# A change to a kernel

A Trainium2 kernel in raw Bass for eight cores. Each change is traced through the code before it is run; then its result is given, and at the end why.

## The inputs

From the reference program:

~~~python
D_MODEL = 1024
BATCH = 8
SEQ = 2048
DEPTH = 1
HEAD_DIM = 64
ATTN_HEADS = 8
DILATION_GROUPS = ((128, 1), (512, 4), (2048, 16))
N_GROUPS = len(DILATION_GROUPS)
ATTN_WIDTH = ATTN_HEADS * HEAD_DIM
QKV_WIDTH = N_GROUPS * ATTN_WIDTH
BLOCK = 128
ROPE_THETA = 10000.0
NEG_INF = -1e30
SSM_GROUP = 16
SSM_GROUPS = 32
SSM_WIDTH = SSM_GROUP * SSM_GROUPS
SSM_STATE = 64
DT_MIN = 1e-3
DT_MAX = 1e-1
N_BRANCH = 2
IN_WIDTH = 3 * QKV_WIDTH + SSM_WIDTH + N_BRANCH * D_MODEL
D_FF = -(-(8 * D_MODEL) // (3 * 256)) * 256
DN_ALPHA = (2.0 * DEPTH) ** 0.25
DN_BETA = (8.0 * DEPTH) ** -0.25
LN_EPS = 1e-5
def setup_inputs(seed: int = 0) -> dict:
    key = jax.random.key(seed)
    ks = jax.random.split(key, 24)
    f32 = jnp.float32
    L = DEPTH
    def nrm(k, shape, scale):
        return jax.random.normal(k, shape, f32) * scale
    x = jax.random.normal(ks[0], (BATCH, SEQ, D_MODEL), f32)
    w_in = nrm(ks[1], (L, D_MODEL, IN_WIDTH), D_MODEL ** -0.5)
    b_gate = nrm(ks[2], (L, N_BRANCH, D_MODEL), 0.02)
    w_attn_br = nrm(ks[3], (L, ATTN_WIDTH, D_MODEL), ATTN_WIDTH ** -0.5)
    w_ssm_br = nrm(ks[4], (L, SSM_WIDTH, D_MODEL), SSM_WIDTH ** -0.5)
    w_out = nrm(ks[5], (L, D_MODEL, D_MODEL), DN_BETA * D_MODEL ** -0.5)
    ssm_a_re = -0.5 + nrm(ks[6], (L, SSM_GROUPS, SSM_STATE), 0.01)
    ssm_a_im = (math.pi * jnp.arange(SSM_STATE, dtype=f32))[None, None, :] + nrm(ks[7], (L, SSM_GROUPS, SSM_STATE), 0.01)
    ssm_log_dt = jax.random.uniform(ks[8], (L, SSM_GROUPS), f32, math.log(DT_MIN), math.log(DT_MAX))
    ssm_b_re = nrm(ks[9], (L, SSM_GROUPS, SSM_STATE, SSM_GROUP), (2 * SSM_GROUP) ** -0.5)
    ssm_b_im = nrm(ks[10], (L, SSM_GROUPS, SSM_STATE, SSM_GROUP), (2 * SSM_GROUP) ** -0.5)
    ssm_c_re = nrm(ks[11], (L, SSM_GROUPS, SSM_GROUP, SSM_STATE), SSM_STATE ** -0.5)
    ssm_c_im = nrm(ks[12], (L, SSM_GROUPS, SSM_GROUP, SSM_STATE), SSM_STATE ** -0.5)
    ssm_d = nrm(ks[13], (L, SSM_WIDTH), 1.0)
    w_glu = nrm(ks[14], (L, SSM_WIDTH, 2 * SSM_WIDTH), SSM_WIDTH ** -0.5)
    ln1_g = 1.0 + nrm(ks[15], (L, D_MODEL), 0.02)
    ln1_b = nrm(ks[16], (L, D_MODEL), 0.02)
    w_ff_gate = nrm(ks[17], (L, D_MODEL, D_FF), D_MODEL ** -0.5)
    w_ff_up = nrm(ks[18], (L, D_MODEL, D_FF), D_MODEL ** -0.5)
    w_ff_down = nrm(ks[19], (L, D_FF, D_MODEL), DN_BETA * D_FF ** -0.5)
    ln2_g = 1.0 + nrm(ks[20], (L, D_MODEL), 0.02)
    ln2_b = nrm(ks[21], (L, D_MODEL), 0.02)
    return {"x": x, "w_in": w_in, "b_gate": b_gate, "w_attn_br": w_attn_br,
            "w_ssm_br": w_ssm_br, "w_out": w_out, "ssm_a_re": ssm_a_re,
            "ssm_a_im": ssm_a_im, "ssm_log_dt": ssm_log_dt, "ssm_b_re": ssm_b_re,
            "ssm_b_im": ssm_b_im, "ssm_c_re": ssm_c_re, "ssm_c_im": ssm_c_im,
            "ssm_d": ssm_d, "w_glu": w_glu, "ln1_g": ln1_g, "ln1_b": ln1_b,
            "w_ff_gate": w_ff_gate, "w_ff_up": w_ff_up, "w_ff_down": w_ff_down,
            "ln2_g": ln2_g, "ln2_b": ln2_b}
~~~

## The kernel

This version passes the check below. Parts that the changes do not touch are left out, as marked.

~~~python
import math
from contextlib import ExitStack
import numpy as np
import concourse.bass as bass
import concourse.mybir as mybir
from concourse.bass_utils import run_bass_kernel_spmd
F32 = mybir.dt.float32
BF16 = mybir.dt.bfloat16
I32 = mybir.dt.int32
AF = mybir.ActivationFunctionType
ALU = mybir.AluOpType
S_LEN = 2048
D = 1024
NKT = 8
# ... lines 15 to 17 left out
DIL = (1, 4, 16)
# ... lines 19 to 22 left out
KROW = 31 * 16
# ... lines 24 to 26 left out
    half = 32
# ... lines 28 to 30 left out
    c["cosT"] = np.tile(np.cos(ang).astype(np.float32), (4, 1))
    c["sinT"] = np.tile(np.sin(ang).astype(np.float32), (4, 1))
# ... lines 33 to 38 left out
def build_program():
    nc = bass.Bass("TRN2", target_bir_lowering=False)
    def din(name, shape, dt=F32):
        return nc.dram_tensor(name, list(shape), dt, kind="ExternalInput").ap()
# ... lines 43 to 45 left out
    w_gate_d = din("w_gate", [8, 128, NKT, 2, 128])
# ... lines 47 to 54 left out
    w_glu_d = din("w_glu", [128, 4, 1024])
    w_ab_d = din("w_attn_br", [128, 4, 1024])
    w_sb_d = din("w_ssm_br", [128, 4, 1024])
    w_out_d = din("w_out", [128, 8, D])
    w_ff_d = din("w_ff", [11, 128, NKT, 2, 256])
    w_fd_d = din("w_ff_down", [128, 22, D])
# ... lines 61 to 64 left out
    gtb = nc.dram_tensor("gtb", [8, 128, NKT, 2, 128], BF16, kind="Internal").ap()
    ffb = nc.dram_tensor("ffb", [11, 128, NKT, 2, 256], BF16, kind="Internal").ap()
    brb = nc.dram_tensor("brb", [128, 20, 1024], BF16, kind="Internal").ap()
    fdb = nc.dram_tensor("fdb", [128, 22, D], BF16, kind="Internal").ap()
    kscr = nc.dram_tensor("kscr", [32, 16, KROW], BF16, kind="Internal").ap()
    def at(name, word, shape, dt):
        return nc.alloc_sbuf_tensor_at(name, list(shape), dt, offset=SBUF0 + 4 * word)
    class Arena:
        def __init__(self, word):
            self.word = word
        def take(self, name, shape, dt):
            n = 1
            for v in shape[1:]:
                n *= v
            t = at(name, self.word, shape, dt)
            self.word += n // 2 if dt == BF16 else n
            assert SBUF0 + 4 * self.word <= 229368, name
            return t
    fixed = Arena(0)
    xT = fixed.take("xT", [128, NKT, S_LEN], BF16)
    ident = fixed.take("ident", [128, 128], BF16)
    ssmc = fixed.take("ssmc", [128, SSMC_W + 6], F32)
    bgate = fixed.take("bgate", [128, 16], F32)
    RHO16 = fixed.take("RHO16", [128, 32], F32)
    TH16 = fixed.take("TH16", [128, 32], F32)
    A0 = fixed.word
    KP = ssmc[:, 0:17]
    CIDX = ssmc[:, 17:145]
    SGN = ssmc[:, 145:146]
    attnT = at("attnT", A0, [128, 4, 4, 512], BF16)
    YgT = at("YgT", A0 + 4096, [128, 4, 4, 512], BF16)
    ar = Arena(A0 + 4096)
# ... lines 97 to 141 stand in the diff
    Wab = at("Wab", A0 + 14336, [128, 4, 1024], BF16)
    Wsb = at("Wsb", A0 + 36352, [128, 4, 1024], BF16)
    Wo = at("Wo", A0 + 40448, [128, 8, 1024], BF16)
    MX = [at("MX%d" % i, A0 + o, [128, 8, 512], BF16) for i, o in enumerate((18432, 22016))]
    WG = [at("WG%d" % i, A0 + o, [128, NKT, 2, 128], BF16)
          for i, o in enumerate((9216, 10240, 11264, 38400, 39424, 20480))]
    NWG = 6
    GT = [[at("GT%d%d" % (i, b), A0 + 35328 + 512 * i + 256 * b, [128, 512], BF16) for b in range(2)] for i in range(2)]
    TM = [[at("TM%d%d" % (i, b), A0 + 33280 + 1024 * i + 512 * b, [128, 512], F32) for b in range(2)] for i in range(2)]
    LN1 = at("LN1", A0 + 24064, [128, 2, D], F32)
    HT1 = [at("HT1%d" % i, A0 + 26112 + 1024 * i, [128, D], F32) for i in range(4)]
# ... lines 153 to 166 left out
    PSALL = es.enter_context(nc.psum_tensor("ps", [128, 8, 512], F32))
    PS = [PSALL[:, i, :] for i in range(8)]
    def sem(name):
        return es.enter_context(nc.semaphore(name))
    def sems(name, n):
        return [sem("%s%d" % (name, i)) for i in range(n)]
    d_ident, d_ssmc, d_rope = sem("d_ident"), sem("d_ssmc"), sem("d_rope")
    d_xin = sems("d_xin", 8)
    d_wqkv = sems("d_wqkv", 2)
    d_wu, d_prm = sem("d_wu"), sem("d_prm")
    d_w1s, d_wds, d_uls, d_ks, d_es = sems("d_w1s", 2), sems("d_wds", 2), sems("d_uls", 4), sem("d_ks"), sems("d_es", 2)
# ... lines 178 to 184 stand in the diff
    g_vones = sem("g_vones")
    p_proj, v_rmul, v_q, g_q = sem("p_proj"), sem("v_rmul"), sem("v_q"), sem("g_q")
    p_v, a_vev = sem("p_v"), sem("a_vev")
    p_qk, a_exp, g_sel, p_pv, v_acc = sem("p_qk"), sem("a_exp"), sem("g_sel"), sem("p_pv"), sem("v_acc")
    a_nln, a_nexp, v_norm = sem("a_nln"), sem("a_nexp"), sem("v_norm")
    v_gen, a_gen = sem("v_gen"), sem("a_gen")
    p_u, a_uev, p_ul, a_ul = sem("p_u"), sem("a_uev"), sem("p_ul"), sem("a_ul")
    g_zero, p_w1, a_w1, p_km, a_km, a_wd = (sem("g_zero"), sem("p_w1"), sem("a_w1"),
                                                    sem("p_km"), sem("a_km"), sem("a_wd"))
    a_ec, g_hp0 = sem("a_ec"), sem("g_hp0")
    p_bu, a_sw, p_y, a_gel, p_yt = sem("p_bu"), sem("a_sw"), sem("p_y"), sem("a_gel"), sem("p_yt")
    p_glu, a_glu, v_ys = sem("p_glu"), sem("a_glu"), sem("v_ys")
    p_gate, a_gate, p_ba, p_bs, v_ma, v_ms, g_mx = (sem("p_gate"), sem("a_gate"), sem("p_ba"), sem("p_bs"),
                                                    sem("v_ma"), sem("v_ms"), sem("g_mx"))
    p_wo, v_res, v_st, a_sq, v_nb, a_ln, v_lg, g_lb = (sem("p_wo"), sem("v_res"), sem("v_st"), sem("a_sq"),
                                                       sem("v_nb"), sem("a_ln"), sem("v_lg"), sem("g_lb"))
    a_hb, p_ht, v_ht = sem("a_hb"), sem("p_ht"), sem("v_ht")
    p_ff, a_sg, v_at, p_dn = sem("p_ff"), sem("a_sg"), sem("v_at"), sem("p_dn")
    x_tiles = x_d.rearrange("(j p) d -> j p d", p=128)
    o_tiles = out_d.rearrange("(j p) d -> j p d", p=128)
    def key_blocks(it, blk):
        nb = S_LEN // (128 * DIL[it % 3])
        return ([blk - 1] if blk % nb else []) + [blk]
    n_masks = {}
    count = 0
    for it in range(6):
# ... lines 211 to 216 stand in the diff
    def chunks(t, n):
        return t.rearrange("p (k c) -> p k c", k=n)
    V = {}
    def dve_program(e):
        dve_prepare(e)
# ... lines 222 to 283 stand in the diff
        return ins.then_inc(v_gen, 1)
    def own(e):
        if k[0]:
            e.wait_ge(v_gen, k[0])
# ... lines 288 to 312 left out
    def dve_prepare(e):
# ... lines 314 to 323 left out
        kb = KP.rearrange("p (o k) -> p o k", o=1).to_broadcast([128, 32, 17])
# ... lines 325 to 391 left out
    def phases(e, q, step):
        ec = ECB[q % 2]
        if step == 0:
            if q >= 2:
                e.wait_ge(d_es[q % 2], 16)
            tt(e, ec[:, 1, :].rearrange("p (g c) -> p g c", g=8),
               CIDX.rearrange("p (o c) -> p o c", o=1).to_broadcast([128, 8, 128]),
               over_cols(TH16[:, 8 * q:8 * q + 8], 128), ALU.mult)
        elif step == 1:
            cp(e, ec[:, 0, :].bitcast(I32), ec[:, 1, :])
        elif step == 2:
            cp(e, ec[:, 0, :], ec[:, 0, :].bitcast(I32))
        else:
            tt(e, ec[:, 1, :], ec[:, 1, :], ec[:, 0, :], ALU.subtract)
            magnitude(e, ec[:, 0, :], ec[:, 1, :])
            V["turn", q] = k[0]
    def states_scan(e, q):
        ec, es2 = EQ[q % 2][:, 0, :], EQ[q % 2][:, 1, :]
# ... lines 410 to 426 left out
    def states_out(e, q):
        ec, es2 = EQ[q % 2][:, 0, :], EQ[q % 2][:, 1, :]
# ... lines 429 to 431 left out
        if q:
            e.wait_ge(p_y, 4 * q)
        tt(e, HP[:, :, 1:128], BM1[:].rearrange("p (g c) -> p g c", g=8)[:, :, 0:127],
           BM2[:].rearrange("p (g c) -> p g c", g=8)[:, :, 0:127], ALU.subtract)
        V["hp", q] = k[0]
    def y_out(e, q):
        for hb in range(2):
            e.wait_ge(p_yt, 2 * q + hb + 1)
            cp(e, YgT[:, :, q, :].rearrange("p a (c t) -> p a c t", t=16)[:, :, :, 8 * hb:8 * hb + 8],
               PS[6 + hb].bitcast(BF16).rearrange("p (t a c) -> p a c t", t=8, a=4))
# ... lines 442 to 448 stand in the diff
            states_out(e, q)
# ... lines 450 to 452 left out
    def ln_stats(e, c):
        for i in range(4):
            j = 4 * c + i
            for nh in range(2):
                hsl = slice(nh * 512, (nh + 1) * 512)
# ... lines 458 to 537 left out
    def dve_ffn(e):
        for qt in range(4):
# ... lines 540 to 555 left out
            for jj in range(4):
                j = qt * 4 + jj
                pre = PRE[j % 2]
                for nh in range(2):
# ... lines 560 to 568 left out
                    e.scalar_tensor_tensor(out=pre[:, hsl], in0=XJ[j % 2][:, hsl], scalar=ALPHA, in1=PS[4 + nh],
                                           op0=ALU.mult, op1=ALU.add).then_inc(v_res, 1)
                e.wait_ge(v_res, 32 + 2 * j + 2)
                dve_norm(e, j, pre, ST[j % 2])
# ... lines 573 to 644 stand in the diff
                               lhsT=block_cols(xT[:, kt, :], d, bp * 2 + sub), rhs=WB[it % 2][:, kt, 512:768],
                               start=(kt == 0), stop=(kt == NKT - 1))
        ins.then_inc(p_v, 1)
    def pe_prepare(e):
        def transpose_x(j):
# ... lines 650 to 653 left out
            for kt in range(NKT):
                ins = e.transpose(pst[:, kt * 128:(kt + 1) * 128], xin[j % 8][:, kt * 128:(kt + 1) * 128], ident[:])
            ins.then_inc(p_xt, 1)
        def maps(q):
            e.wait_ge(v_gen, V["ls", q])
# ... lines 659 to 676 left out
        def chunk_inputs(q):
            e.wait_ge(a_uev, 16)
            for hb in range(2):
# ... lines 680 to 682 left out
                for i in range(8):
                    g8, mh = divmod(8 * hb + i, 2)
                    src = U_sb[:, 8 * q + g8, mh * 8:(mh + 1) * 8, :].rearrange("p s h -> p (s h)")
# ... lines 686 to 697 left out
        for bp in range(8):
# ... lines 699 to 714 left out
    def pe_scan(e):
        def chunk_states(q):
# ... lines 717 to 722 left out
            for g8 in range(8):
# ... lines 724 to 729 left out
                for half in range(2):
                    for mh in range(2):
                        ins = e.matmul(PS[2 + g8 // 4][64 * half:64 * half + 64, csl],
                                       lhsT=w[:, mh * 128 + 64 * (1 - half):mh * 128 + 64 * (1 - half) + 64],
                                       rhs=u[:, mh * 128:(mh + 1) * 128], start=(mh == 0), stop=(mh == 1),
                                       tile_position=(0, 64 * half))
# ... lines 736 to 767 left out
    def pe_mix(e):
        def mixing(tc):
            csl = slice(tc * 512, (tc + 1) * 512)
            if tc == 0:
                e.wait_ge(d_wbr, 16)
                e.wait_ge(v_gen, V["yg", 3])
            for f in range(4):
                n = tc * 4 + f
                for which in range(2):
                    if f >= 2:
                        e.wait_ge(v_ys if which == 0 else a_glu, n - 1)
                    elif tc:
                        e.wait_ge(v_ma if which == 0 else v_ms, tc * 8 - 1 + f)
                    col = (f + 4 * which) * 128
                    for kt in range(4):
                        ins = e.matmul(PS[2 * (f % 2) + which], lhsT=Wglu[:, kt, col:col + 128], rhs=YgT[:, tc, kt, :],
                                       start=(kt == 0), stop=(kt == 3))
# ... lines 785 to 791 stand in the diff
                    if 2 * n + br >= 2:
                        e.wait_ge(a_gate, 2 * n + br - 1)
                    for kt in range(NKT):
                        ins = e.matmul(PS[4 + br], lhsT=WG[n % NWG][:, kt, br, :], rhs=xT[:, kt, csl],
                                       start=(kt == 0), stop=(kt == NKT - 1))
                    ins.then_inc(p_gate, 1)
# ... lines 798 to 845 left out
    def pe_ffn(e):
        e.wait_ge(v_ms, 32)
        for qt in range(4):
            if qt != 2 and qt != 3:
                e.wait_ge(v_ht, 4 * qt + 4)
            for f in range(22):
                n = qt * 22 + f
                kk = n // 2
# ... lines 854 to 880 left out
                    ins.then_inc(p_dn, 1)
# ... lines 882 to 926 stand in the diff
            e.wait_ge(p_xt, j + 1)
            e.activation(out=xT[:, :, j * 128:(j + 1) * 128], in_=chunks(PS[6 + j % 2].bitcast(BF16), NKT),
                         func=AF.Copy).then_inc(a_xev, 1)
        def go(out, in_, func, scale=1.0, bias=0.0):
            e.activation(out=out, in_=in_, func=func, scale=scale, bias=bias).then_inc(a_gen, 1)
        def maps_out(q):
            for hb in range(2):
                e.wait_ge(p_w1, 2 * q + hb + 1)
                if q >= 2 and hb == 0:
                    e.wait_ge(d_w1s[q % 2], 16)
                e.activation(out=W1B[q % 2][:, hb * 1024:(hb + 1) * 1024], in_=PS[2 + hb].bitcast(BF16),
                             func=AF.Copy).then_inc(a_w1, 1)
            e.wait_ge(v_gen, V["xr", q])
            if q >= 2:
                e.wait_ge(d_wds[q % 2], 16)
# ... lines 942 to 968 left out
        for bp in range(8):
# ... lines 970 to 1059 left out
    def pool_program(e):
        e.dma_start(out=ident[:], in_=ident_d).then_inc(d_ident, 16)
        def load_x(j):
            if j >= 8:
                e.wait_ge(p_xt, j - 7)
            e.dma_start(out=xin[j % 8][:], in_=x_tiles[j]).then_inc(d_xin[j % 8], 16)
        def load_qkv(it):
            if it == 1:
                e.wait_ge(p_u, 16)
                e.wait_ge(p_km, 4)
# ... lines 1070 to 1075 stand in the diff
        e.memset(X1[:], 0.0).then_inc(g_zero, 1)
        e.memset(KSB[:], 0.0).then_inc(g_zero, 1)
# ... lines 1078 to 1117 stand in the diff
        e.dma_start(out=XJ[j % 2][:], in_=x_tiles[j]).then_inc(d_xj[j % 2], 16)
    def ln_shift(e, c, i):
        j = 4 * c + i
        e.wait_ge(v_lg, j + 1)
        e.tensor_tensor(out=HT1[i][:], in0=HT1[i][:], in1=LN1[:, 1, :], op=ALU.add).then_inc(g_lb, 1)
# ... lines 1123 to 1130 stand in the diff
                e.wait_ge(v_ms, n + 1)
                if tc >= 2 and dt == 0:
                    e.wait_ge(p_wo, 8 * (tc - 1))
                e.tensor_tensor(out=MX[tc % 2][:, dt, :], in0=TM[n % 2][0][:], in1=TM[n % 2][1][:],
# ... lines 1135 to 1141 stand in the diff
                for j in range(4 * tc - 2, 4 * tc + 2):
                    load_x_rows(e, j)
# ... lines 1144 to 1149 left out
    def pool_ffn(e):
        for j in range(16):
            e.wait_ge(v_lg, 17 + j)
            e.tensor_tensor(out=PRE[j % 2][:], in0=PRE[j % 2][:], in1=LN2[:, 1, :], op=ALU.add).then_inc(g_lb, 1)
            e.wait_ge(g_lb, 17 + j)
            e.dma_start(out=o_tiles[j], in_=PRE[j % 2][:]).then_inc(d_out[j % 2], 16)
    def sp_program(e):
# ... lines 1157 to 1193 left out
        for q in range(4):
            e.wait_ge(a_ec, 2 * q + 2)
            e.dma_start(out=escr[q], in_=ECB[q % 2][:]).then_inc(d_es[q % 2], 16)
        for i in range(2):
            e.wait_ge(d_w1s[i], 32)
            e.wait_ge(d_wds[i], 32)
            e.wait_ge(d_es[i], 32)
        for i in range(4):
            e.wait_ge(d_uls[i], 32)
        e.wait_ge(d_kx, 64 * 16)
        for q in range(4):
# ... lines 1205 to 1231 stand in the diff
                e.wait_ge(p_ff, 4 * (kk - NWS + 1))
            e.dma_start(out=WF[kk % NWS][:], in_=ffb[kk % 11]).then_inc(d_wf[kk % NWS], 16)
        def load_h_rows(j):
            e.wait_ge(v_res, 32 + 2 * (j - 1) if j >= 2 else 32)
# ... lines 1236 to 1247 stand in the diff
                e.wait_ge(p_ba, 16)
                load_wf(0)
# ... lines 1250 to 1256 left out
        e.wait_ge(p_gate, 64)
        load_wf(6)
        e.wait_ge(d_cd, 32)
# ... lines 1260 to 1262 left out
        e.dma_start(out=Wdn[:, 0:14, :], in_=fdb[:, 0:14, :]).then_inc(d_wdn, 16)
# ... lines 1264 to 1332 left out
    for it in range(6):
        hq, g = divmod(it, 3)
        q, k, v = (w_in[:, i * 1536 + g * 512 + hq * 256:i * 1536 + g * 512 + hq * 256 + 256] for i in range(3))
        per_it.append(by_row(np.concatenate([halves(q), halves(k), v], axis=1)))
# ... lines 1337 to 1347 left out
    nb = x.shape[0]
# ... lines 1349 to 1360 left out
~~~

## The check

Each version is built for the chip and then run in the instruction-level simulator with its race detector on. The run must end, and the outputs must be finite and agree with the reference within bounds. A version can fail by a data race, a semaphore race, a deadlock, NaN or inf, wrong values, a read of memory that it has not written, or a refusal by the build. The simulator fills memory that was never written with NaN and refuses most reads of bytes that still belong to an earlier tile. The race detector takes semaphore waits and drains, with what follows from them, as order. Queue order serves between TensorE's matmuls and transposes, except in the row-tile case below; on another engine it does not order a compute instruction's write after an earlier compute instruction's read, whatever the distance. It also counts as data races, when nothing orders them, two engines on one PSUM bank and 32-partition quadrant, reads included; two matmuls from different row tiles of one tiling mode into one bank and quadrant; and two Pool instructions in which different Q7 cores both read or both write the same 16 partitions, the cores being counted from each operand's start partition. A wait on an engine's compute instruction covers its earlier compute instructions. Most reads of SBUF or PSUM bytes last written under another tensor's name are refused, padding included.

## Change 1, to the kernel above

~~~diff
--- before.py
+++ after.py
@@ -97,45 +97,48 @@
     cosT = ar.take("cosT", [128, S_LEN], F32)
     sinT = ar.take("sinT", [128, S_LEN], F32)
     ACC = ar.take("ACC", [128, 4, S_LEN], F32)
-    RT = [[ar.take("rt%d%d" % (i, k), [128, 512], F32) for k in range(4)] for i in range(2)]
+    RA, RB = ar.take("RA", [128, 512], F32), ar.take("RB", [128, 512], F32)
+    RC, RD = ([ar.take("%s%d" % (nm, i), [128, 512], F32) for i in range(2)] for nm in ("RC", "RD"))
     WB = [ar.take("WB%d" % i, [128, NKT, 768], BF16) for i in range(2)]
-    Qg = ar.take("Qg", [128, 2, S_LEN], BF16)
-    Kg = ar.take("Kg", [128, 2, S_LEN], BF16)
-    Vaug = ar.take("Vaug", [128, 16, 4, 128], BF16)
+    Qg, Kg = [], []
+    for i in range(2):
+        Qg.append(ar.take("Qg%d" % i, [128, 2, S_LEN], BF16))
+        Kg.append(ar.take("Kg%d" % i, [128, 2, S_LEN], BF16))
+    Vaug = [ar.take("Vaug%d" % i, [128, 16, 4, 128], BF16) for i in range(2)]
     PB = [ar.take("PB%d" % i, [128, 4, 2, 128], BF16) for i in range(2)]
-    ZT = [at("ZT%d" % i, ar.word + 2048 * i, [128, S_LEN], F32) for i in range(2)]
-    xin = [ar.take("xin%d" % i, [128, D], BF16) for i in range(8)]
-    ECB = [ar.take("ECB%d" % i, [128, 2, 1024], F32) for i in range(2)]
+    ZT = ar.take("ZT", [128, 2, 512], F32)
+    ECB = [at("ECB%d" % i, A0 + 2048 * i, [128, 2, 1024], F32) for i in range(2)]
+    xin = [at("xin%d" % i, A0 + 37888 + 512 * i, [128, D], BF16) for i in range(8)]
     PRM = at("PRM", A0 + 4096, [128, SSMP_W], F32)
     SC = at("SC", A0 + 6400, [128, 16, 32], F32)
     U_sb = at("U_sb", A0 + 8192, [128, 32, 16, 16], BF16)
     W1B = [at("W1B%d" % i, A0 + 12288 + 1024 * i, [128, 2048], BF16) for i in range(2)]
     WDB = [at("WDB%d" % i, A0 + 14336 + 1024 * i, [128, 2048], BF16) for i in range(2)]
     GX = at("GX", A0 + 16384, [128, 2048], F32)
-    GX2 = at("GX2", A0 + 18432, [128, 2048], F32)
+    GX2 = at("GX2", A0 + 29696, [128, 2048], F32)
     PEX, PTU, PKI = (at(nm, A0 + 16384 + 544 * i, [128, 32, 17], F32) for i, nm in enumerate(("PEX", "PTU", "PKI")))
-    PKF = at("PKF", A0 + 18432, [128, 32, 17], F32)
-    Wu = at("Wu", A0 + 23552, [128, NKT, 512], BF16)
-    X1 = at("X1", A0 + 25600, [128, 32, 32], F32)
-    XRF = at("XRF", A0 + 26624, [128, 8, 17, 16], F32)
-    LSB = at("LSB", A0 + 28800, [128, 8, 256], BF16)
+    PKF = at("PKF", A0 + 29696, [128, 32, 17], F32)
+    Wu = at("Wu", A0 + 22528, [128, NKT, 512], BF16)
+    X1 = at("X1", A0 + 24576, [128, 32, 32], F32)
+    XRF = at("XRF", A0 + 25600, [128, 8, 17, 16], F32)
+    LSB = at("LSB", A0 + 27776, [128, 8, 256], BF16)
+    PI = at("PI", A0 + 28800, [128, 32, 17], F32)
     ULB = [at("ULB%d" % i, A0 + 2048 + 512 * i, [128, 1024], BF16) for i in range(4)]
-    ar = Arena(A0 + 39936)
-    KSB = ar.take("KSB", [128, 4, 2, KROW], BF16)
+    KSB = at("KSB", A0 + 31744, [128, 4, 2, KROW], BF16)
+    ar = Arena(A0 + 41984)
     X2 = ar.take("X2", [128, 32, 16], F32)
     Y1 = ar.take("Y1", [128, 32, 16], F32)
     Y2 = ar.take("Y2", [128, 32, 16], F32)
     PR = ar.take("PR", [128, 32, 17], F32)
-    PI = ar.take("PI", [128, 32, 17], F32)
-    MQ = [at("MQ%d" % i, A0 + 16384 + 7168 * i, [128, 5, 2048], BF16) for i in range(2)]
+    MQ = [at("MQ%d" % i, A0 + o, [128, 5, 2048], BF16) for i, o in enumerate((16384, 23552))]
     WI = [MQ[i][:, 3:5, :].rearrange("p a (g m c) -> p (a g) m c", g=4, m=2) for i in range(2)]
-    EQ = [at("EQ%d" % i, A0 + 21504 + 7168 * i, [128, 2, 1024], F32) for i in range(2)]
-    ar = Arena(A0 + 30720)
+    EQ = [at("EQ%d" % i, A0 + o, [128, 2, 1024], F32) for i, o in enumerate((21504, 33792))]
+    Ytok = at("Ytok", A0 + 28672, [128, 16, 128], BF16)
+    ar = Arena(A0 + 29696)
     BM1 = ar.take("BM1", [128, 1024], F32)
     BM2 = ar.take("BM2", [128, 1024], F32)
     BSW = ar.take("BSW", [128, 1024], F32)
     BGS = ar.take("BGS", [128, 1024], F32)
-    Ytok = ar.take("Ytok", [128, 16, 128], BF16)
     HP = at("HP", A0 + 35840, [128, 8, 128], BF16)
     YS = [at("YS%d" % i, A0 + 16384 + 1024 * i, [128, 4, 512], BF16) for i in range(2)]
     Wglu = at("Wglu", A0 + 12288, [128, 4, 1024], BF16)
@@ -178,7 +181,8 @@
     d_kx = sem("d_kx")
     d_mq, d_eq = sems("d_mq", 2), sems("d_eq", 2)
     d_wbr, d_wg, d_wo = sem("d_wbr"), sems("d_wg", NWG), sem("d_wo")
-    d_cg, d_cf, d_cd, d_cb = sem("d_cg"), sem("d_cf"), sem("d_cd"), sem("d_cb")
+    d_wgf, d_gs = sems("d_wgf", NWG), sems("d_gs", NWG)
+    d_cf, d_cd, d_cb = sem("d_cf"), sem("d_cd"), sem("d_cb")
     d_ln1, d_ln2, d_wdn, d_wf = sem("d_ln1"), sem("d_ln2"), sem("d_wdn"), sems("d_wf", NWS)
     d_xj, d_hs, d_out, d_hj = sems("d_xj", 2), sems("d_hs", 4), sems("d_out", 2), sems("d_hj", 2)
     p_xt, a_xev = sem("p_xt"), sem("a_xev")
@@ -211,6 +215,8 @@
         for blk in range(16):
             count += len(key_blocks(it, blk))
             n_masks[it, blk] = count
+    def units(bi):
+        return range(3 * bi // 2, 3 * (bi + 1) // 2)
     def block_cols(t, d, bi):
         r, b = divmod(bi, S_LEN // (128 * d))
         return t[:, b * 128 * d:(b + 1) * 128 * d].rearrange("p (a r) -> p a r", r=d)[:, :, r]
@@ -222,62 +228,85 @@
         e.wait_ge(p_w1, 8)
         e.wait_ge(p_km, 4)
         e.wait_ge(a_wd, 4)
-        for i in range(2):
-            e.wait_ge(d_w1s[i], 32)
-            e.wait_ge(d_wds[i], 32)
         e.wait_ge(d_rope, 32)
+        for u in range(16):
+            rope(e, 0, u)
         for it in range(6):
-            hq, g = divmod(it, 3)
-            d = DIL[g]
-            for c in range(8):
-                n = it * 8 + c
-                qk, tc = divmod(c, 4)
-                b1, b2 = (0, 1) if c % 2 == 0 else (2, 3)
-                ra, rb, rc, rd = RT[c % 2]
-                csl = slice(tc * 512, (tc + 1) * 512)
-                cs, sn = cosT[:, csl], sinT[:, csl]
-                e.wait_ge(p_proj, 2 * n + 1)
-                e.tensor_tensor(out=ra[:], in0=PS[b1], in1=cs, op=ALU.mult).then_inc(v_rmul, 1)
-                if n >= 2:
-                    e.wait_ge(g_q, n - 1)
-                e.tensor_tensor(out=rc[:], in0=PS[b1], in1=sn, op=ALU.mult).then_inc(v_rmul, 1)
-                e.wait_ge(p_proj, 2 * n + 2)
-                e.tensor_tensor(out=rb[:], in0=PS[b2], in1=sn, op=ALU.mult).then_inc(v_rmul, 1)
-                e.tensor_tensor(out=rd[:], in0=PS[b2], in1=cs, op=ALU.mult).then_inc(v_rmul, 1)
-                e.wait_ge(v_rmul, 4 * n + 3)
-                e.tensor_tensor(out=(Qg if qk == 0 else Kg)[:, 0, csl], in0=ra[:], in1=rb[:],
-                                op=ALU.subtract).then_inc(v_q, 1)
-            if it == 3:
-                for i in range(4):
-                    e.wait_ge(d_uls[i], 32)
-                norm_mul(e, 0)
-                e.wait_ge(v_norm, 4)
-            if it == 1:
-                e.wait_ge(d_ks, 16 * 16)
             for bi in range(16):
-                if 1 <= it <= 4 and bi in (3, 5, 7, 9):
-                    phases(e, it - 1, (bi - 3) // 2)
-                nb = S_LEN // (128 * d)
-                r, b = divmod(bi, nb)
-                po = PS[4 + bi % 2]
-                dst = ACC[:, :, b * 128 * d:(b + 1) * 128 * d].rearrange("p h (m r) -> p h m r", r=d)[:, :, :, r]
-                src = po.rearrange("p (h m) -> p h m", h=4)
-                e.wait_ge(p_pv, it * 16 + bi + 1)
-                if g == 0:
-                    e.tensor_copy(out=dst, in_=src).then_inc(v_acc, 1)
-                else:
-                    if bi == 0:
-                        e.wait_ge(v_acc, it * 16)
-                    e.tensor_tensor(out=dst, in0=src, in1=dst, op=ALU.add).then_inc(v_acc, 1)
+                if it < 5:
+                    if it == 0 and bi == 0:
+                        e.wait_ge(d_ks, 16 * 16)
+                    for u in units(bi):
+                        if u < 16:
+                            rope(e, it + 1, u)
+                phases_step(e, it, bi)
+                if it == 3 and bi % 4 == 0:
+                    norm_mul(e, 0, bi // 4)
+                if it == 0 and bi == 0:
+                    for i in range(2):
+                        e.wait_ge(d_w1s[i], 32)
+                        e.wait_ge(d_wds[i], 32)
+                accumulate(e, it, bi)
         dve_scan(e)
         dve_mix(e)
         dve_ffn(e)
-    def norm_mul(e, hq):
-        for hh in range(4):
-            h = hq * 4 + hh
-            e.wait_ge(a_nexp, h + 1)
-            e.tensor_tensor(out=attnT[64 * (h % 2):64 * (h % 2) + 64, :, h // 2, :], in0=chunks(ACC[0:64, hh, :], 4),
-                            in1=chunks(ZT[1][0:64, :], 4), op=ALU.mult).then_inc(v_norm, 1)
+    def rope(e, it, u):
+        c, half = divmod(u, 2)
+        n = it * 8 + c
+        qk, tc = divmod(c, 4)
+        ps = PS[2 * (c % 2) + half if it == 0 else 6 + half]
+        csl = slice(tc * 512, (tc + 1) * 512)
+        cs, sn = cosT[:, csl], sinT[:, csl]
+        e.wait_ge(p_proj, 2 * n + half + 1)
+        if half == 0:
+            if n:
+                e.wait_ge(v_q, n)
+            e.tensor_tensor(out=RA[:], in0=ps, in1=cs, op=ALU.mult).then_inc(v_rmul, 1)
+            if n >= 2:
+                e.wait_ge(g_q, n - 1)
+            e.tensor_tensor(out=RC[n % 2][:], in0=ps, in1=sn, op=ALU.mult).then_inc(v_rmul, 1)
+        else:
+            e.tensor_tensor(out=RB[:], in0=ps, in1=sn, op=ALU.mult).then_inc(v_rmul, 1)
+            e.tensor_tensor(out=RD[n % 2][:], in0=ps, in1=cs, op=ALU.mult).then_inc(v_rmul, 1)
+            e.wait_ge(v_rmul, 4 * n + 3)
+            e.tensor_tensor(out=(Qg if qk == 0 else Kg)[it % 2][:, 0, csl], in0=RA[:], in1=RB[:],
+                            op=ALU.subtract).then_inc(v_q, 1)
+    def accumulate(e, it, bi):
+        d = DIL[it % 3]
+        r, b = divmod(bi, S_LEN // (128 * d))
+        dst = ACC[:, :, b * 128 * d:(b + 1) * 128 * d].rearrange("p h (m r) -> p h m r", r=d)[:, :, :, r]
+        src = PS[4 + bi % 2].rearrange("p (h m) -> p h m", h=4)
+        e.wait_ge(p_pv, it * 16 + bi + 1)
+        if it == 3 and bi % 4 == 0:
+            e.wait_ge(v_norm, bi + 4)
+        if it % 3 == 0:
+            e.tensor_copy(out=dst, in_=src).then_inc(v_acc, 1)
+        else:
+            if bi == 0:
+                e.wait_ge(v_acc, it * 16)
+            e.tensor_tensor(out=dst, in0=src, in1=dst, op=ALU.add).then_inc(v_acc, 1)
+    PHASE_STEPS = {(0, 3): (0, 0), (0, 5): (0, 1), (0, 7): (0, 2), (0, 9): (0, 3),
+                   (1, 3): (1, 0), (1, 5): (1, 1), (1, 7): (1, 2), (1, 9): (1, 3),
+                   (2, 0): (2, 0), (2, 1): (2, 1), (2, 3): (2, 2), (2, 4): (2, 3),
+                   (2, 7): (3, 0), (2, 9): (3, 1), (2, 11): (3, 2), (2, 12): (3, 3)}
+    PHASE_SINES = {(0, 11): 0, (1, 11): 1, (2, 6): 2, (2, 14): 3}
+    def phases_step(e, it, bi):
+        if (it, bi) in PHASE_STEPS:
+            q, step = PHASE_STEPS[it, bi]
+            if (q, step) == (1, 0):
+                for i in range(4):
+                    e.wait_ge(d_uls[i], 32)
+            phases(e, q, step)
+    def norm_mul(e, hq, tc):
+        if hq == 0 and tc == 0:
+            for i in range(2):
+                e.wait_ge(d_es[i], 32)
+        csl = slice(tc * 512, (tc + 1) * 512)
+        for pr in range(2):
+            e.wait_ge(a_nexp, 8 * hq + 2 * tc + pr + 1)
+            for i in range(2):
+                e.tensor_tensor(out=attnT[64 * i:64 * i + 64, tc, 2 * hq + pr, :], in0=ACC[0:64, 2 * pr + i, csl],
+                                in1=ZT[0:64, i, :], op=ALU.mult).then_inc(v_norm, 1)
     k = [0]
     def mark(ins):
         k[0] += 1
@@ -442,7 +471,8 @@
         V["yg", q] = k[0]
     def dve_scan(e):
         states_scan(e, 0)
-        norm_mul(e, 1)
+        for tc in range(4):
+            norm_mul(e, 1, tc)
         states_out(e, 0)
         for q in range(1, 4):
             states_scan(e, q)
@@ -573,72 +603,86 @@
     def pe_program(e):
         e.wait_ge(d_ident, 16)
         pe_prepare(e)
+        e.wait_ge(a_w1, 8)
+        for u in range(16):
+            qk_proj(e, 0, u)
+        scores(e, 0, 0)
         for it in range(6):
-            hq, g = divmod(it, 3)
-            d = DIL[g]
-            wb = WB[it % 2]
-            e.wait_ge(d_wqkv[it % 2], 16 * (it // 2 + 1))
-            for c in range(8):
-                n = it * 8 + c
-                qk, tc = divmod(c, 4)
-                for half in range(2):
-                    bank = 2 * (c % 2) + half
-                    if c >= 2:
-                        e.wait_ge(v_rmul, 4 * (n - 2) + 2 + 2 * half)
-                    elif it:
-                        e.wait_ge(a_exp, 16 * it)
-                    else:
-                        e.wait_ge(a_uev, 16)
-                        e.wait_ge(a_w1, 8)
-                    off = (qk * 2 + half) * 128
-                    for kt in range(NKT):
-                        ins = e.matmul(PS[bank], lhsT=wb[:, kt, off:off + 128],
-                                       rhs=xT[:, kt, tc * 512:(tc + 1) * 512], start=(kt == 0), stop=(kt == NKT - 1))
-                    ins.then_inc(p_proj, 1)
-            if it:
-                for bp in range(8):
-                    values_proj(e, it, bp)
-            def scores(bi):
-                if bi == 0:
-                    e.wait_ge(v_q, 8 * (it + 1))
-                    e.wait_ge(g_q, 8 * (it + 1))
-                    e.wait_ge(a_vev, 8 * (it + 1))
-                else:
-                    e.wait_ge(a_exp, 16 * it + bi)
-                for hh in range(4):
-                    for ki, kb in enumerate(key_blocks(it, bi)):
-                        for half in range(2):
-                            ins = e.matmul(PSALL[:, hh, ki * 128:(ki + 1) * 128],
-                                           lhsT=block_cols(Kg[32 * hh:32 * hh + 32, half, :], d, kb),
-                                           rhs=block_cols(Qg[32 * hh:32 * hh + 32, half, :], d, bi),
-                                           start=(half == 0), stop=(half == 1), tile_position=(32 * hh, 0))
-                ins.then_inc(p_qk, 1)
-            def values(bi):
-                kbs = key_blocks(it, bi)
-                e.wait_ge(g_sel, n_masks[it, bi])
-                if it == 0 and bi == 0:
-                    e.wait_ge(g_vones, 1)
-                    e.wait_ge(v_gen, V["tap", 3])
-                if 16 * it + bi >= 2:
-                    e.wait_ge(v_acc, 16 * it + bi - 1)
-                for hh in range(4):
-                    for ki, kb in enumerate(kbs):
-                        ins = e.matmul(PS[4 + bi % 2][:, hh * 128:(hh + 1) * 128], lhsT=Vaug[:, kb, hh, :],
-                                       rhs=PB[bi % 2][:, hh, ki, :], start=(ki == 0), stop=(ki == len(kbs) - 1))
-                ins.then_inc(p_pv, 1)
-            scores(0)
             for bi in range(16):
-                if bi + 1 < 16:
-                    scores(bi + 1)
-                values(bi)
+                if it < 5:
+                    for u in units(bi):
+                        if u < 16:
+                            qk_proj(e, it + 1, u)
+                        else:
+                            values_proj(e, it + 1, u - 16)
+                if bi < 15:
+                    scores(e, it, bi + 1)
+                elif it < 5:
+                    scores(e, it + 1, 0)
+                values(e, it, bi)
         pe_scan(e)
         pe_mix(e)
         pe_ffn(e)
+    def qk_proj(e, it, u):
+        c, half = divmod(u, 2)
+        n = it * 8 + c
+        qk, tc = divmod(c, 4)
+        if u == 0:
+            e.wait_ge(d_wqkv[it % 2], 16 * (it // 2 + 1))
+        if it == 0:
+            bank = 2 * (c % 2) + half
+            if c >= 2:
+                e.wait_ge(v_rmul, 4 * (n - 2) + 2 + 2 * half)
+        else:
+            bank = 6 + half
+            if c:
+                e.wait_ge(v_rmul, 4 * (n - 1) + 2 + 2 * half)
+            elif it == 1:
+                e.wait_ge(a_ul, 8)
+            else:
+                e.wait_ge(a_vev, 8 * it)
+        off = (qk * 2 + half) * 128
+        for kt in range(NKT):
+            ins = e.matmul(PS[bank], lhsT=WB[it % 2][:, kt, off:off + 128], rhs=xT[:, kt, tc * 512:(tc + 1) * 512],
+                           start=(kt == 0), stop=(kt == NKT - 1))
+        ins.then_inc(p_proj, 1)
+    def scores(e, it, bi):
+        d = DIL[it % 3]
+        if bi == 0:
+            e.wait_ge(v_q, 8 * (it + 1))
+            e.wait_ge(g_q, 8 * (it + 1))
+        if it or bi:
+            e.wait_ge(a_exp, 16 * it + bi)
+        for hh in range(4):
+            for ki, kb in enumerate(key_blocks(it, bi)):
+                for half in range(2):
+                    ins = e.matmul(PSALL[:, hh, ki * 128:(ki + 1) * 128],
+                                   lhsT=block_cols(Kg[it % 2][32 * hh:32 * hh + 32, half, :], d, kb),
+                                   rhs=block_cols(Qg[it % 2][32 * hh:32 * hh + 32, half, :], d, bi),
+                                   start=(half == 0), stop=(half == 1), tile_position=(32 * hh, 0))
+        ins.then_inc(p_qk, 1)
+    def values(e, it, bi):
+        kbs = key_blocks(it, bi)
+        if bi == 0:
+            e.wait_ge(a_vev, 8 * (it + 1))
+        e.wait_ge(g_sel, n_masks[it, bi])
+        if it == 0 and bi == 0:
+            e.wait_ge(g_vones, 1)
+            e.wait_ge(v_gen, V["tap", 3])
+        if 16 * it + bi >= 2:
+            e.wait_ge(v_acc, 16 * it + bi - 1)
+        for hh in range(4):
+            for ki, kb in enumerate(kbs):
+                ins = e.matmul(PS[4 + bi % 2][:, hh * 128:(hh + 1) * 128], lhsT=Vaug[it % 2][:, kb, hh, :],
+                               rhs=PB[bi % 2][:, hh, ki, :], start=(ki == 0), stop=(ki == len(kbs) - 1))
+        ins.then_inc(p_pv, 1)
     def values_proj(e, it, bp):
         d = DIL[it % 3]
         bank = (6 if it else 4) + bp % 2
-        if bp >= 2 or it >= 2:
+        if bp >= 2:
             e.wait_ge(a_vev, it * 8 + bp - 1)
+        elif it:
+            e.wait_ge(v_rmul, 4 * (8 * it + 7) + 2 + 2 * bp)
         for sub in range(2):
             for kt in range(NKT):
                 ins = e.matmul(PS[bank][:, sub * 256:(sub + 1) * 256],
@@ -785,7 +829,10 @@
                     ins.then_inc(p_glu, 1)
             for dt in range(8):
                 n = tc * 8 + dt
-                e.wait_ge(d_wg[n % NWG], 16 * (n // NWG + 1))
+                if n < 8:
+                    e.wait_ge(d_wgf[n % NWG], 16 * (n // NWG + 1))
+                else:
+                    e.wait_ge(d_wg[n % NWG], 16 * (n // NWG - (1 if n % NWG < 2 else 0)))
                 for br in range(2):
                     if tc >= 3 and dt == 0:
                         e.wait_ge(v_ht, 4 * (tc - 2))
@@ -882,45 +929,51 @@
     def act_program(e):
         act_prepare(e)
         for it in range(6):
-            if it:
-                for bp in range(8):
-                    values_out(e, it, bp)
-            if it == 3:
-                norm_exp(e, 0)
             for bi in range(16):
-                n = 16 * it + bi
-                nk = len(key_blocks(it, bi))
-                e.wait_ge(p_qk, n + 1)
-                if n >= 2:
-                    e.wait_ge(p_pv, n - 1)
-                e.activation(out=PB[bi % 2][:, :, 0:nk, :],
-                             in_=PSALL[:, 0:4, 0:nk * 128].rearrange("p h (k q) -> p h k q", k=nk),
-                             func=AF.Exp, scale=0.125).then_inc(a_exp, 1)
-                if 1 <= it <= 4 and bi == 13:
-                    ec = ECB[(it - 1) % 2]
-                    e.wait_ge(v_gen, V["turn", it - 1])
+                exponential(e, it, bi)
+                if it < 5:
+                    for u in units(bi):
+                        if u >= 16:
+                            values_out(e, it + 1, u - 16)
+                if it == 3 and bi in (0, 2, 5, 9):
+                    norm_exp(e, 0, (0, 2, 5, 9).index(bi))
+                if (it, bi) in PHASE_SINES:
+                    q = PHASE_SINES[it, bi]
+                    ec = ECB[q % 2]
+                    e.wait_ge(v_gen, V["turn", q])
                     e.activation(out=ec[:, 1, :], in_=ec[:, 1, :], func=AF.Sin, scale=SGN).then_inc(a_ec, 1)
                     e.activation(out=ec[:, 0, :], in_=ec[:, 0, :], func=AF.Sin, scale=-TWO_PI,
                                  bias=math.pi / 2).then_inc(a_ec, 1)
-        norm_exp(e, 1)
+        for tc in range(4):
+            norm_exp(e, 1, tc)
         act_scan(e)
         act_mix(e)
         act_ffn(e)
-    def norm_exp(e, hq):
+    def exponential(e, it, bi):
+        n = 16 * it + bi
+        nk = len(key_blocks(it, bi))
+        e.wait_ge(p_qk, n + 1)
+        if n >= 2:
+            e.wait_ge(p_pv, n - 1)
+        e.activation(out=PB[bi % 2][:, :, 0:nk, :],
+                     in_=PSALL[:, 0:4, 0:nk * 128].rearrange("p h (k q) -> p h k q", k=nk),
+                     func=AF.Exp, scale=0.125).then_inc(a_exp, 1)
+    def norm_exp(e, hq, tc):
         e.wait_ge(v_acc, 48 * (hq + 1))
-        for hh in range(4):
-            h = 4 * hq + hh
-            if h:
-                e.wait_ge(a_nexp, h)
-            e.activation(out=ZT[0][64:128, :], in_=ACC[64:128, hh, :], func=AF.Ln).then_inc(a_nln, 1)
-            e.wait_ge(a_nln, h + 1)
-            if h:
-                e.wait_ge(v_norm, h)
-            e.activation(out=ZT[1][0:64, :], in_=ZT[0][64:128, :], func=AF.Exp, scale=-1.0).then_inc(a_nexp, 1)
+        for pr in range(2):
+            n = 8 * hq + 2 * tc + pr
+            if n:
+                e.wait_ge(a_nexp, n)
+            e.activation(out=ZT[64:128, :, :], in_=ACC[64:128, 2 * pr:2 * pr + 2, tc * 512:(tc + 1) * 512],
+                         func=AF.Ln).then_inc(a_nln, 1)
+            e.wait_ge(a_nln, n + 1)
+            if n:
+                e.wait_ge(v_norm, 2 * n)
+            e.activation(out=ZT[0:64, :, :], in_=ZT[64:128, :, :], func=AF.Exp, scale=-1.0).then_inc(a_nexp, 1)
     def values_out(e, it, bp):
         bank = (6 if it else 4) + bp % 2
         e.wait_ge(p_v, 8 * it + bp + 1)
-        e.activation(out=Vaug[:, bp * 2:bp * 2 + 2, :, 0:64],
+        e.activation(out=Vaug[it % 2][:, bp * 2:bp * 2 + 2, :, 0:64],
                      in_=PS[bank].rearrange("p (s h c) -> p s h c", s=2, h=4), func=AF.Copy).then_inc(a_vev, 1)
     def act_prepare(e):
         def x_out(j):
@@ -1070,6 +1123,18 @@
             if it >= 2:
                 e.wait_ge(p_v, 8 * (it - 1))
             e.dma_start(out=WB[it % 2][:], in_=w_qkv_d[it]).then_inc(d_wqkv[it % 2], 16)
+        def copies(it):
+            if it == 0:
+                e.wait_ge(d_ks, 16 * 16)
+                for lo, src in ((0, w_glu_d), (4, w_ab_d), (8, w_sb_d)):
+                    e.dma_start(out=brb[:, lo:lo + 4, :], in_=src).then_inc(d_cb, 16)
+            if it == 1:
+                e.dma_start(out=brb[:, 12:20, :], in_=w_out_d).then_inc(d_cb, 16)
+            for kk in {1: (0, 1), 2: (2, 3, 4, 5), 3: (6, 7, 8, 9), 4: (10,)}.get(it, ()):
+                e.dma_start(out=ffb[kk], in_=w_ff_d[kk]).then_inc(d_cf, 16)
+            if it >= 4:
+                fsl = slice(11 * (it - 4), 11 * (it - 3))
+                e.dma_start(out=fdb[:, fsl, :], in_=w_fd_d[:, fsl, :]).then_inc(d_cd, 16)
         for j in range(4):
             load_x(j)
         load_qkv(0)
@@ -1078,40 +1143,37 @@
         for j in range(4, 16):
             load_x(j)
         e.dma_start(out=Wu[:], in_=w_u_d).then_inc(d_wu, 16)
-        e.memset(Vaug[:, :, :, 64:128], 1.0).then_inc(g_vones, 1)
+        for i in range(2):
+            e.memset(Vaug[i][:, :, :, 64:128], 1.0).then_inc(g_vones, 1)
+        load_qkv(1)
+        for c in range(8):
+            rope_add(e, 0, c)
         for it in range(6):
-            if it + 1 < 6:
-                load_qkv(it + 1)
-            if it == 0:
-                e.wait_ge(d_rope, 32)
-                e.dma_start(out=brb[:, 0:4, :], in_=w_glu_d).then_inc(d_cb, 16)
-                e.dma_start(out=brb[:, 4:8, :], in_=w_ab_d).then_inc(d_cb, 16)
-                e.dma_start(out=brb[:, 8:12, :], in_=w_sb_d).then_inc(d_cb, 16)
-                e.dma_start(out=brb[:, 12:20, :], in_=w_out_d).then_inc(d_cb, 16)
-                e.dma_start(out=gtb[0:4], in_=w_gate_d[0:4]).then_inc(d_cg, 16)
-                e.dma_start(out=gtb[4:8], in_=w_gate_d[4:8]).then_inc(d_cg, 16)
-            elif it <= 3:
-                for kk in range(4 * it - 4, min(11, 4 * it)):
-                    e.dma_start(out=ffb[kk], in_=w_ff_d[kk]).then_inc(d_cf, 16)
-            else:
-                fsl = slice(11 * (it - 4), 11 * (it - 3))
-                e.dma_start(out=fdb[:, fsl, :], in_=w_fd_d[:, fsl, :]).then_inc(d_cd, 16)
-            for c in range(8):
-                n = it * 8 + c
-                qk, tc = divmod(c, 4)
-                e.wait_ge(v_rmul, 4 * n + 4)
-                e.tensor_tensor(out=(Qg if qk == 0 else Kg)[:, 1, tc * 512:(tc + 1) * 512], in0=RT[c % 2][2][:],
-                                in1=RT[c % 2][3][:], op=ALU.add).then_inc(g_q, 1)
             for bi in range(16):
-                e.wait_ge(a_exp, 16 * it + bi + 1)
-                kbs = key_blocks(it, bi)
-                for ki, kb in enumerate(kbs):
-                    pv = PB[bi % 2][:, :, ki, :]
-                    sg = 1 if kb == bi else -1
-                    e.affine_select(out=pv, in_=pv, pattern=[[0, 4], [sg, 128]], base=0, channel_multiplier=-sg,
-                                    compare_op=ALU.is_ge, fill=0.0).then_inc(g_sel, 1)
+                mask(e, it, bi)
+                if it < 5:
+                    for u in units(bi):
+                        if u < 16 and u % 2:
+                            rope_add(e, it + 1, u // 2)
+                if bi == 0:
+                    if it < 4:
+                        load_qkv(it + 2)
+                    copies(it)
         pool_mix(e)
         pool_ffn(e)
+    def rope_add(e, it, c):
+        n = it * 8 + c
+        qk, tc = divmod(c, 4)
+        e.wait_ge(v_rmul, 4 * n + 4)
+        e.tensor_tensor(out=(Qg if qk == 0 else Kg)[it % 2][:, 1, tc * 512:(tc + 1) * 512], in0=RC[n % 2][:],
+                        in1=RD[n % 2][:], op=ALU.add).then_inc(g_q, 1)
+    def mask(e, it, bi):
+        e.wait_ge(a_exp, 16 * it + bi + 1)
+        for ki, kb in enumerate(key_blocks(it, bi)):
+            pv = PB[bi % 2][:, :, ki, :]
+            sg = 1 if kb == bi else -1
+            e.affine_select(out=pv, in_=pv, pattern=[[0, 4], [sg, 128]], base=0, channel_multiplier=-sg,
+                            compare_op=ALU.is_ge, fill=0.0).then_inc(g_sel, 1)
     def load_x_rows(e, j):
         if j >= 2:
             e.wait_ge(v_res, 2 * (j - 1))
@@ -1123,8 +1185,17 @@
         e.wait_ge(g_lb, j + 1)
         e.dma_start(out=hscr[j * 128:(j + 1) * 128, :], in_=HT1[i][:]).then_inc(d_hs[i], 16)
     def pool_mix(e):
-        e.wait_ge(v_norm, 8)
+        e.wait_ge(v_norm, 32)
         e.memset(HP[:, :, 0:1], 0.0).then_inc(g_hp0, 1)
+        def load_wg(n):
+            if n == 5:
+                e.wait_ge(p_y, 12)
+            if n >= NWG:
+                e.wait_ge(p_gate, 2 * (n - NWG) + 2)
+                e.wait_ge(d_gs[n % NWG], 16)
+            e.dma_start(out=WG[n % NWG][:], in_=w_gate_d[n]).then_inc(d_wgf[n % NWG], 16)
+        for n in range(6):
+            load_wg(n)
         for tc in range(4):
             for dt in range(8):
                 n = tc * 8 + dt
@@ -1135,7 +1206,9 @@
                                 op=ALU.add).then_inc(g_mx, 1)
                 if tc >= 2 and 3 <= dt < 7:
                     ln_shift(e, tc - 2, dt - 3)
-                if n == 0:
+                if n < 2:
+                    load_wg(6 + n)
+                if n == 2:
                     load_x_rows(e, 0)
                     load_x_rows(e, 1)
             if tc:
@@ -1205,27 +1278,29 @@
             if q == 0:
                 e.wait_ge(v_q, 48)
                 e.wait_ge(g_q, 48)
-                e.wait_ge(p_v, 40)
+                e.wait_ge(p_v, 48)
             elif q == 1:
-                e.wait_ge(p_qk, 96)
-                e.wait_ge(p_v, 48)
+                e.wait_ge(p_pv, 80)
             else:
                 e.wait_ge(p_y, 4 * (q - 1))
             e.dma_start(out=MQ[q % 2][:], in_=mscr[q]).then_inc(d_mq[q % 2], 16)
             e.dma_start(out=EQ[q % 2][:], in_=escr[q]).then_inc(d_eq[q % 2], 16)
             if q == 2:
-                e.wait_ge(v_norm, 8)
+                e.wait_ge(v_norm, 32)
                 e.wait_ge(d_cb, 64)
                 e.dma_start(out=Wglu[:], in_=brb[:, 0:4, :]).then_inc(d_wbr, 16)
         e.dma_start(out=Wab[:], in_=brb[:, 4:8, :]).then_inc(d_wbr, 16)
         e.dma_start(out=Wsb[:], in_=brb[:, 8:12, :]).then_inc(d_wbr, 16)
-        e.wait_ge(d_cg, 32)
         lnt_v = lnt_d.rearrange("p (k d) -> p k d", k=4)
+        def store_wg(n):
+            e.wait_ge(d_wgf[n % NWG], 16 * (n // NWG + 1))
+            e.dma_start(out=gtb[n], in_=WG[n % NWG][:]).then_inc(d_gs[n % NWG], 16)
         def load_wg(n):
-            if n == 5:
-                e.wait_ge(p_y, 12)
-            if n >= NWG:
-                e.wait_ge(p_gate, 2 * (n - NWG) + 2)
+            e.wait_ge(p_gate, 2 * (n - NWG) + 2)
+            if n < 16:
+                e.wait_ge(d_gs[(n - 8) % NWG], 16 * ((n - 8) // NWG + 1))
+                if n < 14:
+                    e.wait_ge(d_gs[n % NWG], 16 * ((n - NWG) // NWG + 1))
             e.dma_start(out=WG[n % NWG][:], in_=gtb[n % 8]).then_inc(d_wg[n % NWG], 16)
         def load_wf(kk):
             if kk >= NWS:
@@ -1236,12 +1311,14 @@
             e.wait_ge(d_hs[j % 4], 16 * (j // 4 + 1))
             e.dma_start(out=XJ[j % 2][:], in_=hscr[j * 128:(j + 1) * 128, :]).then_inc(d_hj[j % 2], 16)
         for n in range(6):
-            load_wg(n)
+            store_wg(n)
             if n == 2:
                 e.dma_start(out=Wo[:], in_=brb[:, 12:20, :]).then_inc(d_wo, 16)
         e.wait_ge(p_y, 16)
         e.dma_start(out=LN1[:], in_=lnt_v[:, 0:2, :]).then_inc(d_ln1, 16)
-        for n in range(6, 32):
+        store_wg(6)
+        store_wg(7)
+        for n in range(8, 32):
             load_wg(n)
             if n == 24:
                 e.wait_ge(d_cf, 176)
~~~

### Trace

1. Hunks in order.
 - SBUF map: `RT` becomes `RA/RB/RC/RD`. `Qg`, `Kg` and `Vaug` are doubled. `ZT` shrinks. `xin`, `ECB`, `KSB`, `GX2`, `PKF`, `Wu`, `X1`, `XRF`, `LSB`, `PI`, `EQ`, `Ytok` and `BM1` move.
 - Semaphores: `d_cg` goes; `d_wgf` and `d_gs` come. A helper `units` is added.
 - DVE: rope is pipelined one iteration ahead, with `accumulate`, `phases_step` and a per-tc `norm_mul`.
 - PE: `qk_proj`, `scores` and `values` are split; banks 6/7 serve projections for it >= 1; gate waits change.
 - ACT: `exponential` and `norm_exp` are per piece.
 - Pool: `copies`, two `Vaug` memsets, `load_qkv(1)`, `rope_add`, `mask`, and gate loads with casting.
 - SP: new waits for `MQ`/`EQ`, plus `store_wg` and `load_wg`.

2. The map in words past A0, from `ar = Arena(A0 + 4096)`:
 - cosT 4096, sinT 6144, ACC 8192, RA 16384, RB 16896, RC 17408, RD 18432.
 - WB0 19456, WB1 22528, Qg0 25600, Kg0 27648, Qg1 29696, Kg1 31744.
 - Vaug0 33792, Vaug1 37888 to 41984, PB 41984, ZT 43008 to 44032.
 - The prepare arena ends at 41984 + 3*512 + 544 = 44064, while `Wo` already ends at 40448 + 4096 = 44544. Space does not grow past the passing layout.

3. Prepare buffers now lie under attention buffers.
 - `Wu` 22528 and `X1` 24576 lie in WB1.
 - `XRF` 25600 lies in Qg0 and Kg0. `LSB` 27776 and `PI` 28800 lie in Kg0.
 - `GX2` and `PKF` 29696 lie in Qg1, and `KSB` 31744 to 33728 in Kg1.
 - `ECB` 0 to 4096 lies on attnT and, for its second buffer, on `ULB`.
 - `xin` is `A0 + 37888 + 512 * i`, eight of 512 words: 37888 to 41984, exactly Vaug1.

4. WB1: `load_qkv(1)` keeps `e.wait_ge(p_u, 16)` and `e.wait_ge(p_km, 4)`. `Wu` is read by the p_u matmuls, so that reader is covered. Qg0 and Kg0: rope follows `p_w1 >= 8`, `p_km >= 4` and `a_wd >= 4`, which cover the PE and ACT readers of `LSB` and `XRF`. The exact readers of `PI` are left out. Kg1: the first rope of it 1 follows `e.wait_ge(d_ks, 16 * 16)`, so `KSB` has been stored. Pool's half comes after `v_rmul`, hence after that wait too.

5. Vaug1 against `xin`: who first writes Vaug1, and has `xin` been finished with by then? The Pool order is printed without a gap: `load_x(0..3)`, `load_qkv(0)`, memsets of `X1` and `KSB`, `load_x(4..15)`, the `Wu` DMA, then `for i in range(2): e.memset(Vaug[i][:, :, :, 64:128], 1.0).then_inc(g_vones, 1)`, and only then `load_qkv(1)`.

6. Run by hand. `load_x(j)` for j >= 8 has `e.wait_ge(p_xt, j - 7)`. For j = 8 that is p_xt 1, for j = 15 it is p_xt 8. So when Pool passes the last wait, the transposes of tiles 0 to 7 are known complete. Tiles 8 to 15 have DMAs issued into `xin[0..7]`, and nothing shows that any of them has landed or been read. The `Wu` DMA has no wait. The memset of Vaug[0] has no overlap with `xin`. The memset of Vaug[1] writes half of every 128-element run across 37888 to 41984, that is, inside all eight `xin` tiles.

7. Is there another order? The DMA that wrote `xin[7]` for tile 15 signals `d_xin[7]`, which the printed Pool code never waits on. Issue on the Pool queue gives no completion: the Trainium skill says a DMA's data is known to have landed only when the full semaphore increment has arrived. PE reads the tiles through `e.transpose(pst..., xin[j % 8]...)` and signals `p_xt`; Pool would need p_xt 16 and has only 8. The waits p_u 16 and p_km 4 would help, but they sit in `load_qkv(1)`, after the memset. So the memset is unordered against the DMA writes of tiles 8 to 15 and the PE reads of those tiles. In the old layout `xin` was at 35840 to 39936 and `Vaug` at 30720 to 34816, so the unguarded memset was harmless there. This is a data race.

8. Might the time spent on the Vaug[0] memset hide it? That spaces the accesses, but time is not order to the detector. If the memset lands before a transpose, the transpose also reads bytes last written as Vaug1, or ones in place of x.

9. PSUM, remaining places. For it >= 1, `qk_proj` uses 6 + half behind `v_rmul` 4(n-1)+2 or +4, and `values_proj` first waits `v_rmul` 4(8it+7)+2+2bp. These match rope's increments: RA and RC for half 0, RB and RD for half 1. For it 1 the `a_ul >= 8` wait frees banks 6/7. `scores(0,0)` reuses banks 0 to 3 after `g_q >= 8`, which implies v_rmul 32. Consistent.

10. Deadlock: `units(0)` is {0}, `units(10)` is {15, 16}, `units(15)` is {22, 23}. DVE at (0,0) wants p_proj 17, which PE issues before `values(0,0)`. PE's next wait, `a_exp >= 1`, follows from `scores(0,0)`. No cycle appears in these trips.

11. Vones: `values` waits g_vones 1 only, which covers Vaug0. For it 1 the `g_sel` wait is on later Pool instructions and a wait covers earlier ones, so Vaug1's ones are ordered for that reader.

12. Normalisation: `norm_mul(0, 0)` waits for both `d_es` at 32, so all four `ECB` stores are done before attnT is written. Phase (1,0) waits on `d_uls` before ECB1. `accumulate` at it 3 waits v_norm 4, 8, 12, 16, equal to the multiplies issued so far.

13. Gates: at n = 6, `d_wgf[0]` reaches 32 and `d_gs[0] >= 16` guards the overwrite. At n = 8 PE waits `d_wg[2]` 16, at n = 12 `d_wg[0]` 16. The counts agree. MQ1 and EQ1 follow `p_pv >= 80`, the last use of Qg0, Kg0 and Vaug0.

14. Weighing: the first fault is in the opening phase. The Vaug[1] memset over `xin` is unordered with the loads and transposes of tiles 8 to 15 on every schedule. Stale or foreign reads would be its consequence. A data race report is the expected failure.

Verdict before the run: it fails with a data race (chance of passing: 4 in 100).

### Result

The version failed with a data race.

~~~text
RaceCondition: Single-core race (core 0)
WRITE(Vaug1_67) without proper synchronization with prior op READ(xin0_73) which is PE instruction #81, but this WRITE is only synchronized with PE instructions through #64.
Prior Instruction I-2422 :  PE Matmult out=[dt.bfloat16@ps_set+6144:[[8192, 128], [1, 128]]] in=[dt.bfloat16@ident_44_set:[[128, 128], [1, 128]], dt.bfloat16@xin0_73_set:[[1024, 128], [1, 128]]] start_tensor_calc=True stop_tensor_calc=True is_transpose=True tile_size=(128, 128) tile_position=(0, 0) 
Current Instruction I-12239 :  PL Memset out=[dt.bfloat16@Vaug1_67_set+64:[[8192, 128], [128, 64], [1, 64]]] mode=Const constant=16256  update:S[g_vones]++1
~~~

## Trying a fix

Steps 6 and 7 found this: Pool's memset of `Vaug1` overwrites `xin0` while PE instruction #81 may still read it, since the load waits order Pool only through #64. The repair supplies `p_xt` 16 before that memset, which also covers the loads the transposes waited for.

~~~diff
--- before.py
+++ after.py
@@ -1144,6 +1144,7 @@
             load_x(j)
         e.dma_start(out=Wu[:], in_=w_u_d).then_inc(d_wu, 16)
-        for i in range(2):
-            e.memset(Vaug[i][:, :, :, 64:128], 1.0).then_inc(g_vones, 1)
+        e.memset(Vaug[0][:, :, :, 64:128], 1.0).then_inc(g_vones, 1)
+        e.wait_ge(p_xt, 16)
+        e.memset(Vaug[1][:, :, :, 64:128], 1.0).then_inc(g_vones, 1)
         load_qkv(1)
         for c in range(8):
~~~

All sixteen transposes now precede the memset of `Vaug[1]`, so no `xin` tile is live there. The `Wu` load is already issued, and `load_qkv(1)` waits for later PE work anyway, so no new cycle is seen. `g_vones` still gains its first count early. The remaining risk is a second fault hidden so far, in the moved prepare buffers or the gate loads; the printed orders there hold. Chance of passing: 77 in 100.

The patched version deadlocked.

~~~text
DeadlockException: Deadlock detected!
simulate(): machine quiescent with 5 timeline(s) still parked — deadlock:
  Core 0: ACT waits for DVE, DVE waits for PE, PE waits for ACT.
  Core 0: ACT is stuck at I-11280 (EventSemaphore, just before kernel.py:972): v_norm (Sem190) is 4 and must be >= 6. DVE I-843 (TensorTensor, kernel.py:308) would add 1, but comes 8 instructions after I-835, where DVE is stuck; 27 more instructions would add to it.
  Core 0: DVE is stuck at I-835 (EventSemaphore, just before kernel.py:283): p_pv (Sem186) is 51 and must be >= 52. PE I-5163 (Matmult, kernel.py:676) would add 1, but comes 26 instructions after I-5137, where PE is stuck; 44 more instructions would add to it.
[cut]
~~~

### A second try, on top of the first

The run shows the race gone and a deadlock that it hid. ACT has 4 in `v_norm` and needs 6: `2 * n` for n = 3, the second piece of `norm_exp(e, 0, 1)`, placed after trip 2 of it 3. DVE multiplies that chunk's first piece only in `norm_mul` at trip 4, and is stuck in `accumulate(e, 3, 3)` at `p_pv` 52. The message is cut before PE's wait; by the code it is `a_exp` 52 in `scores(e, 3, 4)`, while ACT has reached 51. The change set this off with `(0, 2, 5, 9)`. Chunks 2 and 3 repeat it: DVE takes them at trips 8 and 12. Each chunk needs ACT's part no earlier than trip 4 * tc - 1. Trips 0, 4, 8, 12 meet DVE's own, leaving its order and counts alone.

~~~diff
--- before.py
+++ after.py
@@ -936,6 +936,6 @@
                         if u >= 16:
                             values_out(e, it + 1, u - 16)
-                if it == 3 and bi in (0, 2, 5, 9):
-                    norm_exp(e, 0, (0, 2, 5, 9).index(bi))
+                if it == 3 and bi in (0, 4, 8, 12):
+                    norm_exp(e, 0, bi // 4)
                 if (it, bi) in PHASE_SINES:
                     q = PHASE_SINES[it, bi]
~~~

When ACT enters chunk tc it has issued the exponential of trip 4 * tc, so PE can finish `values` of the trip before and DVE can reach `norm_mul`. That trip's rope needs only projections and Pool adds already reachable. `accumulate` still waits for the chunk's multiplies before overwriting `ACC`. The remaining risk is a fault in the scan or the gate loads, which the run had not reached; their printed counts agree, though many lines there are left out. Chance of passing: 79 in 100.

The patched version passed the check.

The run confirms the added wait and the moved trips together. The first edit alone deadlocked, the second was not run alone, and the patched version was not run on a chip. The patch cures both faults. It gives up the early memset of `Vaug[1]` and ACT's trips 2, 5 and 9. That the transposes waited for their loads rests on left-out lines.

## Why change 1 failed

Two rules decide. The checker, as the first message shows, wants one engine's read and another's later write to be synchronized, by semaphore waits or drains and what follows from them. The passing kernel kept `xin` at 35840 to 39936 and `Vaug` at 30720 to 34816, so its memset needed none. A chip could be harmed: the skill pages call the engines independent, so ones could replace x before a transpose, or a late load could overwrite the ones in `Vaug1`.

The second rule concerns the deadlock: on an in-order engine a wait blocks all that follows, so what raises the semaphore must not depend on that engine's later instructions. ACT's wait stood before the exponential on which, through PE and DVE, the multiply depended. Before the change `norm_exp(e, 0)` ran whole before the first exponential of it 3, and `norm_mul(e, 0)` before the first accumulation, so no trip stood between a piece and its multiply.

The trace in hindsight. The predicted failure was right, by the real cause; steps 5 to 7 decided it.

False, step 10: "units(10) is {15, 16}". `range(3 * bi // 2, 3 * (bi + 1) // 2)` at 10 is range(15, 16), so {15}; 16 belongs to units(11).

Step 10 ran no it-3 trip, and step 12 checked only DVE, so the cycle that the first try's run met went unseen. Placing ACT's chunks at trips 0, 4, 8 and 12, where DVE multiplies them, broke it in the patched version.

Step 4 leaves the readers of `PI` to left-out lines. The patched version passed with `PI` where the change put it.

To carry over. When a remap overlays a buffer on a ring still being loaded, check that the first write's waits count every use of the ring, not just those that gate the last load. When work is spread over pipeline trips, run each engine's in-order waits for a middle trip too.
